# A change to a kernel

A Trainium2 kernel in raw Bass. Each change is traced through the code before it is run; then its result is given, and at the end why.

## The inputs

From the reference program:

~~~python
D_MODEL = 1024
BATCH = 1
SEQ = 256
DEPTH = 2
EPS = 1e-6
RET_HEADS = 4
RET_DK = 128
RET_DV = 128
RET_CHUNK = 128
ROPE_BASE = 10000.0
DA_PATTERNS = ((128, 1), (512, 4), (2048, 16))
DA_HEADS_PER_GROUP = 4
DA_HEADS = DA_HEADS_PER_GROUP * len(DA_PATTERNS)
DA_DH = 64
ML_HEADS = 4
ML_DK = 64
ML_DV = 128
ML_CHUNK = 128
ML_CONV = 4
D_FF = 2816
N_EXPERTS = 8
TOP_K = 2
D_FF_EXPERT = 3584
SPLIT_SIZES = (RET_HEADS * RET_DK, RET_HEADS * RET_DK, RET_HEADS * RET_DV, RET_HEADS * RET_DV,
               DA_HEADS * DA_DH, DA_HEADS * DA_DH, DA_HEADS * DA_DH,
               ML_HEADS * ML_DK, ML_HEADS * ML_DK, ML_HEADS * ML_DV, ML_HEADS * ML_DV, ML_HEADS, ML_HEADS,
               D_MODEL, D_MODEL, D_MODEL)
P_IN = sum(SPLIT_SIZES)
kernel_name = 'hybrid_gated_retention_dilattn_mlstm_moe'
_drawn_inputs = setup_inputs
def setup_inputs(seed: int = 0) -> dict:
    key = jax.random.key(seed)
    ks = jax.random.split(key, 24)
    f32 = jnp.float32
    def nrm(k, shape, scale):
        return jax.random.normal(k, shape, f32) * scale
    n_dense = (DEPTH + 1) // 2
    n_moe = DEPTH // 2
    ret_w = RET_HEADS * RET_DV
    da_out = DA_HEADS_PER_GROUP * DA_DH
    ml_w = ML_HEADS * ML_DV
    return {
        'x': nrm(ks[0], (BATCH, SEQ, D_MODEL), 1.0),
        'norm1_w': 1.0 + nrm(ks[1], (DEPTH, D_MODEL), 0.05),
        'w_in': nrm(ks[2], (DEPTH, D_MODEL, P_IN), D_MODEL ** -0.5),
        'ret_norm_w': 1.0 + nrm(ks[3], (DEPTH, ret_w), 0.05),
        'da_q_norm_w': 1.0 + nrm(ks[4], (DEPTH, DA_DH), 0.05),
        'da_k_norm_w': 1.0 + nrm(ks[5], (DEPTH, DA_DH), 0.05),
        'ml_conv_w': nrm(ks[6], (DEPTH, ML_CONV, 2 * ML_HEADS * ML_DK), ML_CONV ** -0.5),
        'ml_i_bias': nrm(ks[7], (DEPTH, ML_HEADS), 0.1),
        'ml_f_bias': jnp.linspace(3.0, 6.0, ML_HEADS, dtype=f32)[None, :] + nrm(ks[8], (DEPTH, ML_HEADS), 0.1),
        'ml_norm_w': 1.0 + nrm(ks[9], (DEPTH, ml_w), 0.05),
        'w_br_ret': nrm(ks[10], (DEPTH, ret_w, D_MODEL), ret_w ** -0.5),
        'w_br_da': nrm(ks[11], (DEPTH, da_out, D_MODEL), da_out ** -0.5),
        'w_br_ml': nrm(ks[12], (DEPTH, ml_w, D_MODEL), ml_w ** -0.5),
        'w_out': nrm(ks[13], (DEPTH, D_MODEL, D_MODEL), D_MODEL ** -0.5),
        'norm2_w': 1.0 + nrm(ks[14], (DEPTH, D_MODEL), 0.05),
        'ffn_w_gate': nrm(ks[15], (n_dense, D_MODEL, D_FF), D_MODEL ** -0.5),
        'ffn_w_up': nrm(ks[16], (n_dense, D_MODEL, D_FF), D_MODEL ** -0.5),
        'ffn_w_down': nrm(ks[17], (n_dense, D_FF, D_MODEL), D_FF ** -0.5),
        'moe_w_router': nrm(ks[18], (n_moe, D_MODEL, N_EXPERTS), D_MODEL ** -0.5),
        'moe_b_router': nrm(ks[19], (n_moe, N_EXPERTS), 0.01),
        'moe_w_gate': nrm(ks[20], (n_moe, N_EXPERTS, D_MODEL, D_FF_EXPERT), D_MODEL ** -0.5),
        'moe_w_up': nrm(ks[21], (n_moe, N_EXPERTS, D_MODEL, D_FF_EXPERT), D_MODEL ** -0.5),
        'moe_w_down': nrm(ks[22], (n_moe, N_EXPERTS, D_FF_EXPERT, D_MODEL), D_FF_EXPERT ** -0.5),
    }
def setup_inputs(seed=0):
    import zlib
    import numpy as np
    out = dict(_drawn_inputs(seed))
    spreads = {}
    factors = {'da_q_norm_w': 7.983, 'da_k_norm_w': 4.295, 'ml_i_bias': 64.0, 'moe_b_router': 3.716}
    for name, (base, spread) in spreads.items():
        noise = np.random.default_rng([zlib.crc32(name.encode()), seed]).standard_normal(out[name].shape)
        drawn = base * np.exp(spread * noise) if base else spread * noise
        out[name] = __import__('jax').numpy.asarray(drawn.astype(out[name].dtype))
    for name, factor in factors.items():
        out[name] = (out[name] * factor).astype(out[name].dtype)
    return out
~~~

## The kernel

This version passes the check below. Parts that the changes do not touch are left out, as marked.

~~~python
from contextlib import ExitStack
import math
import numpy as np
import concourse.bass as bass
from concourse import mybir
F32 = mybir.dt.float32
F32R = mybir.dt.float32r
I32 = mybir.dt.int32
ALU = mybir.AluOpType
ACT = mybir.ActivationFunctionType
AX = mybir.AxisListType.X
P = 128
D = 1024
KD = D // P
S = 256
TT = S // P
DEPTH = 2
EPS = 1e-6
RH, RDV = 4, 128
GROUPS = ((128, 1), (512, 4), (2048, 16))
NG = len(GROUPS)
GH, DH = 4, 64
NH = NG * GH
MH, MDK, MDV = 4, 64, 128
TAPS = 4
FF = 2816
NE, FE = 8, 3584
C = 512
SLOT = 4 * C
KH = KD // 2
BLK = 3 * P
GW = 32 + MH
IN_DV_END = 2048 + 3 * NH * DH
IN_QK = IN_DV_END
IN_MV = IN_QK + 2 * MH * MDK
IN_GATES = IN_MV + 2 * MH * MDV
IN_G = IN_GATES + 2 * MH
P_IN = IN_G + 3 * D
Z_RV, Z_RG, Z_DQ = 1024, 1536, 2048
# ... lines 40 to 46 stand in the diff
ROUND = 6
N_LOOP = 8
N_G = 6
A_SLOTS = 2 + 2 * N_LOOP + 6 + 2 * N_G + 2 + 1 + 2 + 4
F_CHUNKS = FF // C
F_SLOTS = 6 * (F_CHUNKS + 1)
E_CHUNKS = FE // C
E_SLOTS = 6 * E_CHUNKS
F_TILES = TT * (F_CHUNKS + 1)
# ... lines 56 to 59 left out
ITEMS = NE + EXTRA
E_LANES = tuple(s % 4 for s in range(4)) + tuple(s % 3 for s in range(6)) + tuple(s % 4 for s in range(E_SLOTS - 10))
E_HEAD, E_PAIR = 10, 2 * ROUND
CAP = P
CONST = {}
SMALL = {}
def _place(table, parts):
    at = 0
# ... lines 68 to 71 left out
N_CONST = _place(CONST, [("ident", P), ("rot", 2 * TT * 64), ("decay", RH * BLK), ("damask", NG * BLK),
# ... lines 73 to 76 left out
def build(nc, a):
    with ExitStack() as ctx:
# ... lines 79 to 82 left out
        def over(place, name, shape, dt, at=0):
            return nc.alloc_sbuf_tensor_at("sb_" + name, shape, dt, offset=home[place] + at)
        def sem(name):
            return ctx.enter_context(nc.semaphore(name))
        const = sb("const", [P, N_CONST])
# ... lines 88 to 95 left out
        ahi = sb("ahi", [P, 4, S], F32R)
        alo = sb("alo", [P, 4, S], F32R)
        w1 = sb("w1", [P, TT * D])
        w2 = sb("w2", [P, GH * BLK])
        w4a = sb("w4a", [P, 4, S + TAPS - 1])
        w4b = sb("w4b", [P, 4, S])
        rows = sb("rows", [MH, 3, S])
# ... lines 103 to 106 left out
        ps = ctx.enter_context(nc.psum_tensor("ps", [P, 8, 512], F32))
        tok_rows = nc.dram_tensor("tok_rows_dram", [S, D], F32).ap()
        out_rows = nc.dram_tensor("out_rows_dram", [ITEMS * P, D], F32).ap()
        table = nc.dram_tensor("table_dram", [ITEMS * P, 1], I32).ap()
# ... lines 111 to 116 stand in the diff
            return small[:, SMALL[name][0] + at:SMALL[name][0] + at + n]
        zf = z[:, :, :].rearrange("p t n -> p (t n)")
        ident, tri, ones, iota = con("ident"), con("tri"), con("ones"), con("iota")
        rot = con("rot").rearrange("p (t f d) -> p t f d", t=TT, f=2)
        decay = con("decay").rearrange("p (h n) -> p h n", h=RH)
        damask = con("damask").rearrange("p (g n) -> p g n", g=NG)
        mlmask = con("mlmask")
        def stat(at, n):
            return st[:, at:at + n]
        ss2, rstd2 = stat(0, 2), stat(2, 2)
# ... lines 127 to 129 left out
        mss, mrs, mden = stat(52, 8), stat(60, 8), stat(68, 8)
# ... lines 131 to 136 left out
        lg = stat(252, 16).rearrange("p (t n) -> p t n", t=TT)
        m1 = stat(268, 16).rearrange("p (t n) -> p t n", t=TT)
        m2 = stat(284, 16).rearrange("p (t n) -> p t n", t=TT)
        rt = stat(300, 16).rearrange("p (t n) -> p t n", t=TT)
        v12 = stat(316, 8).rearrange("p (t n) -> p t n", t=TT)
# ... lines 142 to 148 stand in the diff
        rtmp = stat(420, 16).rearrange("p (t n) -> p t n", t=TT)
        ssh = stat(436, 2 * TT).rearrange("p (h t) -> p h t", h=2)
# ... lines 151 to 155 left out
        w1t = w1[:, :].rearrange("p (t n) -> p t n", t=TT)
        big1 = w1[:, 0:TT * 512].rearrange("p (t n) -> p t n", t=TT)
        big2 = w1[:, TT * 512:].rearrange("p (t n) -> p t n", t=TT)
# ... lines 159 to 161 left out
        y_sb = z[:, :, Z_G:Z_G + D]
        act_sb = spare[:, 0:TT * C].rearrange("p (t n) -> p t n", t=TT)
# ... lines 164 to 174 stand in the diff
        raw_a = [sem(f"raw_a{i}") for i in range(RING_A)]
        raw_b = [sem(f"raw_b{i}") for i in range(RING_B)]
        hi_done = sem("hi_done")
        split = sem("split")
        narrow_hi, narrow_lo = sem("narrow_hi"), sem("narrow_lo")
        total_in, mean_ok, root_ok, half_ok = sem("total_in"), sem("mean_ok"), sem("root_ok"), sem("half_ok")
        used = sem("used")
        ident_in, consts_in, x_in, out_done = sem("ident_in"), sem("consts_in"), sem("x_in"), sem("out_done")
        dve_chain = sem("dve_chain")
        x_rest = sem("x_rest")
        x_half, y_half, tok_ok, table_in = sem("x_half"), sem("y_half"), sem("tok_ok"), sem("table_in")
        rstd_ok, diag_ok, rrow_mm = sem("rstd_ok"), sem("diag_ok"), sem("rrow_mm")
        ht_turned, ht_hi, ht_lo = sem("ht_turned"), sem("ht_hi"), sem("ht_lo")
        yt_turned = sem("yt_turned")
        conv_pad, conv_y, conv_act = (sem(n) for n in ("conv_pad", "conv_y", "conv_act"))
        z8_mm, row_abs, row_exp, row_ln, rows_ok = (
            sem(n) for n in ("z8_mm", "row_abs", "row_exp", "row_ln", "rows_ok"))
        col_t, col_sb, col_exp = sem("col_t"), sem("col_sb"), sem("col_exp")
        z_out, g_out = sem("z_out"), sem("g_out")
        rg_act, mo_act = sem("rg_act"), sem("mo_act")
        rot_step = sem("rot_step")
        rqk_t, rqk_sb, rsc_mm, rsc_sb, rpv_mm, rpv_sq, ro_out = (
            sem(n) for n in ("rqk_t", "rqk_sb", "rsc_mm", "rsc_sb", "rpv_mm", "rpv_sq", "ro_out"))
        dsq, dsum, dn_ok = sem("dsq"), sem("dsum"), sem("dn_ok")
        dqk_t, dqk_sb, dsc_mm, dsc_sb, dexp, dp_t, dp_sb, dpv_mm, dpv_sb = (
            sem(n) for n in ("dqk_t", "dqk_sb", "dsc_mm", "dsc_sb", "dexp", "dp_t", "dp_sb", "dpv_mm", "dpv_sb"))
        dln, dlse, dwt, do_out = sem("dln"), sem("dlse"), sem("dwt"), sem("do_out")
        msel_mm, mdw_in, mdw, msc_mm, msc_sb, mpv_mm, mh_sb, msq, mo_out = (
            sem(n) for n in ("msel_mm", "mdw_in", "mdw", "msc_mm", "msc_sb", "mpv_mm", "mh_sb", "msq", "mo_out"))
        ot_t, ot_hi, ot_lo, br_half, br_out = (sem(n) for n in ("ot_t", "ot_hi", "ot_lo", "br_half", "br_out"))
        sig_ok, x_end = sem("sig_ok"), sem("x_end")
        silu, a_ok, a_t, a_hi, a_lo, d_out = (sem(n) for n in ("silu", "a_ok", "a_t", "a_hi", "a_lo", "d_out"))
        lg_mm, lg_e, lg_d, sel_ok, cnt_mm, route_ok = (
            sem(n) for n in ("lg_mm", "lg_e", "lg_d", "sel_ok", "cnt_mm", "route_ok"))
        pick_ok, gather_mm, gt_hi, gt_lo, y_ok = (
# ... lines 210 to 218 stand in the diff
        def ordinal(layer, phase, s):
            return layer * (A_SLOTS if phase == "A" else F_SLOTS) + s
# ... lines 221 to 227 left out
        def wait_lo(eng, layer, phase, s, r=0):
            eng.wait_ge(split, number(layer, phase, s, r) + 1)
# ... lines 230 to 249 left out
        def e_lane(s):
            k = E_LANES[s % E_SLOTS]
            return (whi[:, k, :], wlo[:, k, :]) if k < RING_L else (whi4[:, :], wlo4[:, :])
# ... lines 253 to 256 left out
        def e_hi_of(act, s, r):
            act.wait_ge(raw_b[s % RING_B], (r + (F_SLOTS + s) // RING_B + 1) * 16)
            if 0 <= s < RING_L and isinstance(r, int):
                act.wait_ge(used, number(1, "B", s) + 1 - RING_L)
            elif s == RING_L and isinstance(r, int):
                wait_lo(act, 1, "A", A_SLOTS - 1)
            else:
                wait_used(act, 1, "B", e_freed(s), r)
            nc.scalar.activation(e_lane(s)[0], ringb[:, s % RING_B, :], ACT.Copy).then_inc(hi_done, 1)
        def e_lo_of(dve, s, r):
            hi, lo = e_lane(s)
            dve.wait_ge(hi_done, number(1, "B", s, r) + 1)
            nc.vector.tensor_tensor(lo, ringb[:, s % RING_B, :], hi.bitcast(F32), ALU.subtract).then_inc(split, 1)
        def wait_used(eng, layer, phase, s, r=0):
            eng.wait_ge(used, number(layer, phase, s, r) + 1)
        Q_HALF, Q_MV, Q_MO, Q_G = N_LOOP, N_LOOP + 1, N_LOOP + 2, N_LOOP + 3
        N_Q = Q_G + N_G
        S_BR = 2 + 2 * N_Q
        def chunk(q):
            if q < N_LOOP:
                return q * C, q * C, C
            if q == Q_HALF:
                return N_LOOP * C, N_LOOP * C, IN_DV_END - N_LOOP * C
            if q <= Q_MO:
                return IN_MV + (q - Q_MV) * C, Z_MV + (q - Q_MV) * C, C
            return IN_G + (q - Q_G) * C, Z_G + (q - Q_G) * C, C
        HALF = FF - F_CHUNKS * C
        def width(layer, phase, s):
            if phase == "A" and 2 <= s < S_BR:
                return KH * chunk((s - 2) // 2)[2]
# ... lines 287 to 291 left out
        def _(sp):
            def load(layer, phase, s, src, r=0, k=KH):
                wait_split(sp, layer, phase, s, r)
                size, sems, _ = ring(phase)
                dst = raw_slot(layer, phase, s)[:, 0:width(layer, phase, s)].rearrange("p (k n) -> p k n", k=k)
                sp.dma_start(dst, src).then_inc(sems[ordinal(layer, phase, s) % size], 16)
# ... lines 298 to 305 left out
            for layer in range(DEPTH):
# ... lines 307 to 351 left out
                else:
                    gu = [a[n][0].rearrange("e d f -> (e d) f") for n in ("moe_w_gate", "moe_w_up")]
                    wd = a["moe_w_down"][0].rearrange("e f d -> (e f) d")
                    def load_round(e, j):
# ... lines 356 to 367 left out
                        for h in range(2):
                            load(1, "B", E_SLOTS - 2 + h, from_d(h, e * FE + (E_CHUNKS - 1) * C),
                                 r=j * E_CHUNKS, k=2)
                    load_round(0, 0)
                    sp.wait_ge(route_ok, 1)
# ... lines 373 to 384 stand in the diff
        def _(pool):
            def split_narrow(src):
                pool.tensor_copy(nhi, src).then_inc(narrow_hi, 1)
                pool.wait_ge(narrow_hi, DEPTH + 1)
                pool.tensor_tensor(nlo, src, nhi.bitcast(F32), ALU.subtract).then_inc(narrow_lo, 1)
            def split_gates(layer):
                src = par("gates", layer * KD * 8, KD * 8).rearrange("p (k g) -> p k g", g=8)
# ... lines 392 to 395 left out
                at = (slice(0, MH), slice(32, GW))
# ... lines 397 to 438 left out
            def at_rows(ap):
                return bass.IndirectOffsetOnAxis(ap=ap, axis=0)
# ... lines 441 to 444 left out
            for c in range(2):
                for t in range(TT):
                    pool.indirect_dma_start(table, at_rows(table_row[c][t]), tok_id[t], None).then_inc(table_out, 16)
# ... lines 448 to 451 left out
            pool.wait_ge(rows_filled, (ITEMS - NE + 1) // TT * 16)
            pool.wait_ge(route_ok, 1)
            last = pool.value_load(eid[0:1, 14:15], min_val=NE - 1, max_val=ITEMS - 1)
            def wait_then(sem_, value):
                pool.wait_ge(sem_, value)
                pool.sem_inc(passed, 1)
            with pool.Fori(0, last) as j:
                wait_then(gather_mm, j * 2 + 2)
                pool.tensor_copy(idx_now, idx[:, bass.ds(j + 13, 1)]).then_inc(idx_ok, 1)
                wait_then(idx_ok, j + 1)
                pool.indirect_dma_start(tok, None, tok_rows, at_rows(idx_now)).then_inc(tok_in, 16)
                wait_then(y_ok, j + 1)
# ... lines 464 to 475 stand in the diff
            return 6 + b % 2 if n % 3 == 0 else 4 + b
# ... lines 477 to 479 left out
        def _(pe):
            def mm3(out, lh, ll, rh, rl, start, stop):
                nc.tensor.matmul(out, lh, rh, start=start, stop=False)
                nc.tensor.matmul(out, ll, rh, start=False, stop=False)
                return nc.tensor.matmul(out, lh, rl, start=False, stop=stop)
            def mm(out, l, r, start=True, stop=True):
                return nc.tensor.matmul(out, l, r, start=start, stop=stop)
            def turn(out, src):
                n = src.shape[0]
                return nc.tensor.transpose(out, src, ident[0:n, 0:n])
            def product(layer, phase, s, r, banks, lhs, rows0, first, last, n=C, k=KH, mid=None, ready=None):
                wait_lo(pe, layer, phase, s, r)
                ln = lane(layer, phase, s)
                hi = whi[:, ln, 0:k * n].rearrange("p (k n) -> p k n", k=k)
                lo = wlo[:, ln, 0:k * n].rearrange("p (k n) -> p k n", k=k)
# ... lines 495 to 519 left out
            for layer in range(DEPTH):
# ... lines 521 to 525 left out
                def conv_chunk(h):
# ... lines 527 to 529 left out
                    hi, lo = (w[:, lane(layer, "A", s), :].rearrange("p (k n) -> p k n", n=C) for w in (whi, wlo))
# ... lines 531 to 600 left out
                def weighted(bank0, src, vcol, width, m_of=None):
                    for h in range(4):
                        o = slice(h * width, (h + 1) * width)
                        v = [z[:, t, vcol + h * width:vcol + (h + 1) * width] for t in range(TT)]
                        mm(ps[:, bank0, o], src(h)[:, 0:P], v[0])
                        mm(ps[:, bank0 + 1, o], src(h)[:, P:S], v[0], stop=False)
                        m = mm(ps[:, bank0 + 1, o], src(h)[:, S:BLK], v[1], start=False)
                    return m
# ... lines 609 to 642 left out
                def da_out(g):
                    pe.wait_ge(dp_sb, layer * NG + g + 1)
                    weighted(6, lambda h: blkz[:, h // 2, h % 2, :], Z_DV + g * GH * DH, DH).then_inc(dpv_mm, 1)
# ... lines 646 to 650 left out
                def ml_scores():
# ... lines 652 to 654 left out
                    for h in range(MH):
                        r = slice(h % 2 * MDK, (h % 2 + 1) * MDK)
                        q, k = w4b[r, h // 2, :], w4b[r, 2 + h // 2, :]
                        mm(ps[:, 4 + h, 0:S], k[:, 0:P], q)
                        m = mm(ps[:, 4 + h, S:BLK], k[:, P:S], q[:, P:S])
                    m.then_inc(msc_mm, 1)
# ... lines 661 to 672 stand in the diff
                        for t in range(TT):
                            m = turn(ps[:, bank, kk * S + t * P:kk * S + (t + 1) * P],
# ... lines 675 to 694 left out
                def branch(slot, bank, lhs, mid=None):
                    product(layer, "A", S_BR + slot, 0, (bank, bank + 1), lhs, 0, True, True, mid=mid)
                def turn_y(half):
# ... lines 698 to 703 stand in the diff
                pe.wait_ge(mo_out, L)
                turn_out(3, 4, Z_MO)
# ... lines 706 to 711 left out
                hi, lo = (w[:, ln, :].rearrange("p (k n) -> p k n", k=2) for w in (whi, wlo))
# ... lines 713 to 738 left out
                if layer == 0:
# ... lines 740 to 762 left out
                    def f_last(s, t, h, lhs, rows0, k, first):
                        wait_lo(pe, 0, "B", s)
                        ln = lane(0, "B", s)
                        hi, lo = (w[:, ln, 0:k * C].rearrange("p (k n) -> p k n", k=k) for w in (whi, wlo))
# ... lines 767 to 832 left out
                def e_product(s, r, bank, item=None):
                    for h in range(2):
# ... lines 835 to 837 left out
                        hi, lo = (w.rearrange("p (k n) -> p k n", k=KH) for w in e_lane(s + h))
# ... lines 839 to 855 left out
                def e_down(s, n, r, h, at=0, first=False, last=False):
                    pe.wait_ge(a_lo, n + (F_TILES + 1))
                    wait_lo(pe, 1, "B", s + h, r)
                    hi, lo = (w.rearrange("p (k n) -> p k n", k=2) for w in e_lane(s + h))
                    for half in range(2):
                        for kk in range(2):
                            k = 2 * h + kk
                            m = mm3(ps[:, 3 + half, :], ahi[:, k, at:at + CAP], alo[:, k, at:at + CAP],
                                    hi[:, kk, half * C:(half + 1) * C], lo[:, kk, half * C:(half + 1) * C],
                                    first and k == 0, last and k == 3)
                    m.then_inc(used, 1)
                def gather():
                    pe.wait_ge(pick_ok, 1)
# ... lines 869 to 874 left out
                def turn_gathered(n):
                    pe.wait_ge(tok_in, n * 16)
                    for k in range(KD):
# ... lines 878 to 883 stand in the diff
                    e_up(2, n0, n0)
                    def e_round(s, n, r, first=False):
                        e_gate(s, n, r)
                        e_turn(n - 1)
                        e_up(s + 2, n, r)
# ... lines 889 to 895 stand in the diff
                    e_gate(s, n, n0)
                    e_turn(n - 1)
                    if more:
                        turn_gathered(j + 1)
                    e_up(s + 2, n, n0)
# ... lines 901 to 908 stand in the diff
                pe.wait_ge(route_ok, 1)
                last = pe.value_load(eid[0:1, 14:15], min_val=NE - 1, max_val=ITEMS - 1)
# ... lines 911 to 914 left out
        def _(act):
            def turned_hi(n, done, dcount, scale, banks):
                for b in banks:
                    act.wait_ge(done, dcount + b + 1)
                    for kk in range(2):
                        k = 2 * b + kk
                        src = ps[:, turn_bank(n, b), kk * S:(kk + 1) * S]
# ... lines 922 to 925 left out
            nc.scalar.activation(root[:, 0:1], root[:, 64:65], ACT.Copy).then_inc(table_in, 1)
            act.wait_ge(ident_in, 32)
            for layer in range(DEPTH):
# ... lines 929 to 1128 left out
                def e_hi(n, at=0):
                    act.wait_ge(a_t, n + (F_TILES + 1))
                    nc.scalar.activation(ahi[:, :, at:at + CAP], ps[:, 2, :].rearrange("p (k c) -> p k c", k=4),
                                         ACT.Copy).then_inc(a_hi, 1)
                def y_out(s, r, n):
                    wait_used(act, 1, "B", s, r)
                    act.wait_ge(rows_out, n * 16)
                    nc.scalar.activation(ysb[:, :], ps[:, 3:5, :].rearrange("p h n -> p (h n)"),
                                         ACT.Copy).then_inc(y_ok, 1)
                def e_round(s, n, r):
                    e_hi_of(act, s + 4, r)
                    e_hi(n - 1)
                    e_silu(s + 1, n, r)
                    e_hi_of(act, s + 5, r)
                def item(j):
                    n0 = j * E_CHUNKS
                    e_hi_of(act, 4, n0)
                    e_silu(1, n0, n0)
                    e_hi_of(act, 5, n0)
                    e_hi_of(act, 6, n0)
                    e_hi_of(act, 7, n0)
# ... lines 1150 to 1156 stand in the diff
                            for k in range(6, 10):
                                e_hi_of(act, s + k, i * 2 + n0)
                    s = E_SLOTS - 8
                    e_round(s, n0 + (E_CHUNKS - 1), n0)
                    e_hi_of(act, s + 6, n0)
                def edge(j):
                    n0 = j * E_CHUNKS + E_CHUNKS
                    wait_used(act, 1, "B", -5, n0)
                    gathered_hi(j + 1)
                    e_hi_of(act, -1, n0)
                    e_hi(n0 - 1, at=CAP)
                    for s in range(3):
                        e_hi_of(act, s, n0)
                    y_out(-1, n0, j)
                    e_hi_of(act, 3, n0)
# ... lines 1172 to 1175 left out
                last = act.value_load(eid[0:1, 14:15], min_val=NE - 1, max_val=ITEMS - 1)
                with act.Fori(0, last) as j:
                    edge(j)
                    item(j + 1)
# ... lines 1180 to 1186 stand in the diff
            chained = [0]
            def link(ins):
                chained[0] += 1
                ins.then_inc(dve_chain, 1)
                dve.wait_ge(dve_chain, chained[0])
# ... lines 1192 to 1203 left out
            def minus_hi(out, src, scale, hi):
                if scale is None:
                    return V.tensor_tensor(out, src, hi.bitcast(F32), ALU.subtract)
                return V.scalar_tensor_tensor(out=out, in0=src, scalar=scale, in1=hi.bitcast(F32),
                                              op0=ALU.mult, op1=ALU.subtract)
# ... lines 1209 to 1216 left out
            def wide(v, n):
                return v.unsqueeze(len(v.shape)).to_broadcast(list(v.shape) + [n])
            link(V.memset(w4a[:, :, :], 0.0))
            dve.wait_ge(ident_in, 32)
            for layer in range(DEPTH):
# ... lines 1222 to 1267 left out
                                       op1=ALU.max).then_inc(row_abs, 1)
                def z_copy(q, r=0):
# ... lines 1270 to 1277 stand in the diff
                if layer == 0:
                    dve.wait_ge(consts_in, 16)
# ... lines 1280 to 1337 left out
                V.tensor_tensor(blk2, ps[:, 4:8, 0:BLK], decay, ALU.mult).then_inc(rsc_sb, 1)
# ... lines 1339 to 1346 left out
                V.tensor_reduce(rss, big2.rearrange("p t (h d) -> p (t h) d", d=RDV), AX, ALU.add).then_inc(total_in, 1)
                lo_a(3 + 2 * Q_MO)
                wait_root(1)
                link(V.tensor_tensor(big2.rearrange("p t (h d) -> p t h d", d=RDV),
                                     ps[:, 4:6, :].rearrange("p t (h d) -> p t h d", d=RDV),
# ... lines 1352 to 1357 stand in the diff
                    dve.wait_ge(dsc_mm, layer * NG + g + 1)
                    for h in (slice(0, 2), slice(2, 4)):
# ... lines 1360 to 1404 left out
                over = dtmp.unsqueeze(1).to_broadcast([P, NG, 8])
# ... lines 1406 to 1429 left out
                V.tensor_tensor(og[0], og[0], og[2], ALU.add).then_inc(do_out, 1)
# ... lines 1431 to 1443 stand in the diff
                wait_root(2)
                big2h = big2.rearrange("p t (h d) -> p (t h) d", d=MDV)
                link(V.tensor_tensor(big2h, big2h, wide(mrs, MDV), ALU.mult))
                dve.wait_ge(mo_act, L)
                V.tensor_tensor(z[:, :, Z_MO:Z_G], big2, z[:, :, Z_MO:Z_G], ALU.mult).then_inc(mo_out, 1)
# ... lines 1449 to 1602 left out
                m.then_inc(pick_ok, 1)
# ... lines 1604 to 1610 left out
                def pick_sum(src, dst):
                    link(V.tensor_tensor_reduce(out=cnt, in0=selx, in1=src, scale=1.0, scalar=0.0, op0=ALU.mult,
                                                op1=ALU.add, accum_out=dst))
                for n in range(EXTRA):
# ... lines 1615 to 1623 stand in the diff
                    link(V.tensor_tensor(item_, pos, per_token(selx), ALU.mult))
                    link(V.tensor_tensor(item_, item_, per_token(iota[:, 0:NE]), ALU.add))
                    link(V.scalar_tensor_tensor(out=pos, in0=pos, scalar=-float(CAP), in1=posx, op0=ALU.mult,
                                                op1=ALU.add))
                    link(V.scalar_tensor_tensor(out=rowx, in0=item_, scalar=float(CAP), in1=pos, op0=ALU.mult,
                                                op1=ALU.add))
                    link(V.scalar_tensor_tensor(out=item_, in0=pos, scalar=float(ITEMS), in1=item_, op0=ALU.mult,
                                                op1=ALU.add))
                    link(V.scalar_tensor_tensor(out=low, in0=rt, scalar=-4096.0, in1=rowx, op0=ALU.mult, op1=ALU.add))
                    link(V.tensor_scalar(low, low, -1.0, None, ALU.mult))
# ... lines 1634 to 1639 stand in the diff
                        link(V.tensor_tensor(m2, rtmp, item_, ALU.mult))
                        link(V.tensor_reduce(slott[:, c, :], m2, AX, ALU.add))
                        link(V.tensor_tensor(rtmp, rtmp, gatex, ALU.mult))
# ... lines 1643 to 1648 stand in the diff
                    dve.wait_ge(a_t, n + F_TILES)
                    V.tensor_tensor(act_sb[:, 0, :], sil_sb[:, 0, :], ps[:, 1, :], ALU.mult).then_inc(a_ok, 1)
                def e_lo(n, at=0):
                    dve.wait_ge(a_hi, n + (F_TILES + 1))
                    minus_hi(alo[:, :, at:at + CAP], ps[:, 2, :].rearrange("p (k c) -> p k c", k=4), None,
                             ahi[:, :, at:at + CAP]).then_inc(a_lo, 1)
                def e_lo_tokens(j):
                    for k in range(KD):
                        if k % 4 == 0:
                            dve.wait_ge(gt_hi, j * 2 + k // 4 + 1)
                        m = minus_hi(hlo[:, k, 0:CAP], ps[:, 5 + k // 4, k % 4 * P:(k % 4 + 1) * P],
# ... lines 1660 to 1682 stand in the diff
                        for c in range(2):
                            s = E_HEAD + c * ROUND
# ... lines 1685 to 1690 stand in the diff
                    n0 = j * E_CHUNKS + E_CHUNKS
                    e_lo_tokens(j + 1)
                    e_lo(n0 - 1, at=CAP)
                    for s in range(-1, 2):
                        e_lo_of(dve, s, n0)
# ... lines 1696 to 1723 stand in the diff
    def put(name, v):
        lo, hi = CONST[name]
        c[:v.shape[0], lo:hi] = v.reshape(v.shape[0], -1)
    put("ident", np.eye(P, dtype=f))
    half = RDV // 2
# ... lines 1729 to 1735 left out
    decay = np.where(rel >= 0, np.exp(log_gamma[:, None, None] * np.maximum(rel, 0)), 0.0) * RDV ** -0.5
# ... lines 1737 to 1747 left out
def _small(w):
    s = np.zeros((P, N_SMALL), np.float32)
    def put(name, v):
        lo, hi = SMALL[name]
# ... lines 1752 to 1779 left out
~~~

## The check

Each version is built for the chip and then run in the instruction-level simulator with its race detector on. The run must end, and the outputs must be finite and agree with the reference within bounds. A version can fail by a data race, a semaphore race, a deadlock, NaN or inf, wrong values, a read of memory that it has not written, or a refusal by the build. The simulator fills memory that was never written with NaN and refuses most reads of bytes that still belong to an earlier tile.

## Change 1, to the kernel above

~~~diff
--- before.py
+++ after.py
@@ -40,7 +40,7 @@
 Z_DK = Z_DQ + NH * DH
 Z_DV = Z_DK + NH * DH
 Z_MV = IN_DV_END
-Z_MO = Z_MV + MH * MDV
+Z_MO = Z_MV + MH * (MDV + 1)
 Z_G = Z_MO + MH * MDV
 ZW = Z_G + 3 * D
 RING_A, RING_B, RING_L = 2, 6, 3
@@ -111,6 +111,9 @@
         whi4 = over("ringa", "whi4", [P, SLOT], F32R)
         wlo4 = over("ringa", "wlo4", [P, SLOT], F32R, at=4 * SLOT)
         ysb = over("w4a", "ysb", [P, D], F32)
+        yhi = over("w4a", "yhi", [P, D], F32R)
+        ylo = over("w4b", "ylo", [P, D], F32R)
+        spread = over("rows", "spread", [P, S], F32R)
         def con(name):
             return const[:, CONST[name][0]:CONST[name][1]]
         def par(name, at, n=1):
@@ -142,7 +145,7 @@
         posx = stat(324, 16).rearrange("p (t n) -> p t n", t=TT)
         gatex = stat(340, 16).rearrange("p (t n) -> p t n", t=TT)
         slotx, slotg, slott = (stat(c, 2 * TT).rearrange("p (c t) -> p c t", c=2) for c in (356, 360, 366))
-        tokf = stat(364, TT)
+        tokf, rest = stat(364, TT), stat(370, TT)
         cnt, big, rank = stat(372, 8), stat(380, 8), stat(388, 8)
         eidf = stat(396, 16)
         selx = stat(412, 8)
@@ -164,11 +167,15 @@
         sil_sb = spare[:, TT * C:2 * TT * C].rearrange("p (t n) -> p t n", t=TT)
         at = 2 * TT * C
         pick = spare[:, at:at + TT * CAP].rearrange("p (t n) -> p t n", t=TT)
+        at_decay = CONST["decay"][0]
+        rows_of = (w1t, const[:, at_decay:at_decay + TT * D].rearrange("p (t d) -> p t d", t=TT))
         slot_row = [[idx[:, c * TT + t:c * TT + t + 1] for t in range(TT)] for c in range(2)]
         tok_id = [idx[:, 2 * TT + t:2 * TT + t + 1] for t in range(TT)]
         table_row = [[idx[:, 6 + c * TT + t:7 + c * TT + t] for t in range(TT)] for c in range(2)]
         idx_now, idx_all = idx[:, 10:11], idx[:, 12:12 + ITEMS]
         tok = w1t[:, 0, :]
+        ml_value = z[:, :, Z_MV:Z_MO].rearrange("p t (h n) -> p t h n", n=MDV + 1)
+        ml_sum = ps[:, 4:8, 0:2 * (MDV + 1)].rearrange("p b (c n) -> p b c n", n=MDV + 1)
         nhi, nlo = (v[:, 0, 0:KD * NE] for v in (ahi, alo))
         ghi, glo = (v[:, 0:2, :].rearrange("p a n -> p (a n)")[:, 0:KD * GW].rearrange("p (k g) -> p k g", g=GW)
                     for v in (ahi, alo))
@@ -210,9 +217,9 @@
             sem(n) for n in ("pick_ok", "gather_mm", "gt_hi", "gt_lo", "y_ok"))
         table_clear, table_zero, table_out, table_rows, slots_ok, tok_stored = (
             sem(n) for n in ("table_clear", "table_zero", "table_out", "table_rows", "slots_ok", "tok_stored"))
-        idx_ok, tok_in, rows_filled, rows_out, last_out, low_in, low_ok, passed = (
-            sem(n) for n in ("idx_ok", "tok_in", "rows_filled", "rows_out", "last_out", "low_in", "low_ok", "passed"))
-        high_in = [sem(f"high_in{t}") for t in range(TT)]
+        idx_ok, tok_in, rows_filled, rows_out, passed, spread_t, spread_sb, y_part = (
+            sem(n) for n in ("idx_ok", "tok_in", "rows_filled", "rows_out", "passed", "spread_t", "spread_sb", "y_part"))
+        y_hi, y_lo, scat_mm, slot_in, row_sum = sem("y_hi"), sem("y_lo"), sem("scat_mm"), sem("slot_in"), sem("row_sum")
         def number(layer, phase, s, r=0):
             at = layer * (A_SLOTS + F_SLOTS) + (A_SLOTS if phase == "B" else 0) + s
             return r * ROUND + at
@@ -373,12 +380,10 @@
                     items = sp.value_load(eid[0:1, 15:16], min_val=NE, max_val=ITEMS)
                     with sp.Fori(1, items) as j:
                         load_round(sp.value_load(eid[0:1, bass.ds(j, 1)], min_val=0, max_val=NE - 1), j)
-            sp.wait_ge(y_ok, items)
-            sp.dma_start(out_rows[bass.ds(items * P - P, P), :], ysb[:, :]).then_inc(last_out, 16)
             dst = a["out"].rearrange("b (t p) d -> p (b t) d", p=P)
-            for t in range(TT):
-                for h in range(2):
-                    sp.wait_ge(x_end, 2 * t + h + 1)
+            for h in range(2):
+                for t in range(TT):
+                    sp.wait_ge(x_end, 2 * h + t + 1)
                     sp.dma_start(dst[:, t, h * C:(h + 1) * C], x[:, t, h * C:(h + 1) * C]).then_inc(out_done, 16)
             sp.wait_ge(out_done, 2 * TT * 16)
         @block.gpsimd
@@ -464,12 +469,10 @@
                 pool.dma_start(out_rows[bass.ds(j * P, P), :], ysb[:, :]).then_inc(rows_out, 16)
             wait_then(rows_out, last * 16)
             wait_then(gather_mm, last * 2 + 2)
-            for t in range(TT):
-                pool.indirect_dma_start(w1t[:, t, :], None, out_rows, at_rows(slot_row[0][t])).then_inc(low_in, 16)
-            pool.wait_ge(low_ok, 1)
-            pool.wait_ge(last_out, 16)
-            for t in range(TT):
-                pool.indirect_dma_start(w1t[:, t, :], None, out_rows, at_rows(slot_row[1][t])).then_inc(high_in[t], 16)
+            for c in range(2):
+                for t in range(TT):
+                    pool.indirect_dma_start(rows_of[c][:, t, :], None, out_rows,
+                                            at_rows(slot_row[c][t])).then_inc(slot_in, 16)
         def pair(q):
             return 4 - 2 * (q % 3) if q < N_LOOP else 2 * (q % 2)
         def turn_bank(n, b):
@@ -661,12 +664,12 @@
                 def ml_out():
                     pe.wait_ge(msc_sb, L)
                     s = lambda h: blkm[:, h // 2, h % 2, :]
-                    weighted(4, s, Z_MV, MDV)
-                    one = ones[:, 0:1]
                     for h in range(MH):
-                        mm(ps[:, 6, h:h + 1], s(h)[:, 0:P], one)
-                        mm(ps[:, 6, MH + h:MH + h + 1], s(h)[:, P:S], one, stop=False)
-                        m = mm(ps[:, 6, MH + h:MH + h + 1], s(h)[:, S:BLK], one, start=False)
+                        o = [ml_sum[:, 2 * t + h // 2, h % 2, :] for t in range(TT)]
+                        v = [ml_value[:, t, h, :] for t in range(TT)]
+                        mm(o[0], s(h)[:, 0:P], v[0])
+                        mm(o[1], s(h)[:, P:S], v[0], stop=False)
+                        m = mm(o[1], s(h)[:, S:BLK], v[1], start=False)
                     m.then_inc(mpv_mm, 1)
                 def turn_out(n, bank, col):
                     for kk in range(2):
@@ -698,6 +701,7 @@
                     pe.wait_ge(y_half, 2 * layer + half + 1)
                     turn_tokens(y_sb, 3 * layer + 1, yt_turned, (2 * half, 2 * half + 1))
                 pe.wait_ge(do_out, L)
+                pe.wait_ge(mh_sb, L)
                 turn_out(2, 7, Z_DQ)
                 pe.wait_ge(g_out, L * N_G - 1)
                 branch(0, 2, (ahi, alo))
@@ -878,6 +882,32 @@
                         m = turn(ps[:, 5 + k // 4, k % 4 * P:(k % 4 + 1) * P], tok[:, k * P:(k + 1) * P])
                         if k % KH == KH - 1:
                             m.then_inc(gather_mm, 1)
+                def turn_picks():
+                    pe.wait_ge(pick_ok, 2)
+                    for t in range(TT):
+                        m = turn(ps[:, 7, t * P:(t + 1) * P], pick[:, t, :])
+                    m.then_inc(spread_t, 1)
+                def e_down_last(s, n, r):
+                    pe.wait_ge(a_lo, n + (F_TILES + 1))
+                    for half in range(2):
+                        for h in range(2):
+                            if half == 0:
+                                wait_lo(pe, 1, "B", s + h, r)
+                            hi, lo = (w.rearrange("p (k n) -> p k n", k=2) for w in e_lane(s + h))
+                            for kk in range(2):
+                                k = 2 * h + kk
+                                m = mm3(ps[:, 3 + half, :], ahi[:, k, CAP:2 * CAP], alo[:, k, CAP:2 * CAP],
+                                        hi[:, kk, half * C:(half + 1) * C], lo[:, kk, half * C:(half + 1) * C],
+                                        False, k == 3)
+                        m.then_inc(y_part, 1)
+                def scatter():
+                    pe.wait_ge(spread_sb, 1)
+                    for k, bank in enumerate((5, 6, 7, 2)):
+                        if k % TT == 0:
+                            pe.wait_ge(y_lo, k // TT + 1)
+                        half, to = slice(k // TT * C, (k // TT + 1) * C), spread[:, k % TT * P:(k % TT + 1) * P]
+                        mm(ps[:, bank, :], to, yhi[:, half], stop=False)
+                        mm(ps[:, bank, :], to, ylo[:, half], start=False).then_inc(scat_mm, 1)
                 def item(j, more=True):
                     n0 = j * E_CHUNKS
                     e_gate(0, n0, n0, j)
@@ -889,7 +919,11 @@
                         for h in range(2):
                             e_down(s + 4, n - 1, r, h, first=first)
                     e_round(4, n0 + 1, n0, first=True)
-                    with pe.Fori(0, (E_CHUNKS - 3) // 2) as i:
+                    if isinstance(j, int):
+                        e_round(E_HEAD, n0 + 2, n0)
+                        turn_picks()
+                        e_round(E_HEAD + ROUND, n0 + 3, n0)
+                    with pe.Fori(1 if isinstance(j, int) else 0, (E_CHUNKS - 3) // 2) as i:
                         for c in range(2):
                             e_round(E_HEAD + c * ROUND, i * 2 + n0 + 2 + c, i * 2 + n0)
                     s, n = E_SLOTS - 8, n0 + (E_CHUNKS - 1)
@@ -901,8 +935,12 @@
                     e_down(s + 4, n - 1, n0, 0)
                     e_turn(n)
                     e_down(s + 4, n - 1, n0, 1)
-                    for h in range(2):
-                        e_down(s + 6, n, n0, h, at=CAP, last=True)
+                    if more:
+                        for h in range(2):
+                            e_down(s + 6, n, n0, h, at=CAP, last=True)
+                    else:
+                        e_down_last(s + 6, n, n0)
+                        scatter()
                 pe.wait_ge(tok_ok, TT)
                 gather()
                 item(0)
@@ -1150,7 +1188,15 @@
                     e_round(4, n0 + 1, n0)
                     for s in range(E_HEAD, E_HEAD + 4):
                         e_hi_of(act, s, n0)
-                    with act.Fori(0, (E_CHUNKS - 3) // 2) as i:
+                    if isinstance(j, int):
+                        for c in range(2):
+                            s = E_HEAD + c * ROUND
+                            e_round(s, n0 + 2 + c, n0)
+                            for k in range(6, 10):
+                                e_hi_of(act, s + k, n0)
+                        act.wait_ge(spread_t, 1)
+                        nc.scalar.activation(spread[:, :], ps[:, 7, 0:S], ACT.Copy).then_inc(spread_sb, 1)
+                    with act.Fori(1 if isinstance(j, int) else 0, (E_CHUNKS - 3) // 2) as i:
                         for c in range(2):
                             s = E_HEAD + c * ROUND
                             e_round(s, i * 2 + n0 + 2 + c, i * 2 + n0)
@@ -1180,7 +1226,10 @@
                 n1 = last * E_CHUNKS + E_CHUNKS
                 e_hi_of(act, -1, n1)
                 e_hi(n1 - 1, at=CAP)
-                y_out(-1, n1, last)
+                act.wait_ge(rows_out, last * 16)
+                for half in range(2):
+                    act.wait_ge(y_part, half + 1)
+                    nc.scalar.activation(yhi[:, half * C:(half + 1) * C], ps[:, 3 + half, :], ACT.Copy).then_inc(y_hi, 1)
         @block.vector
         def _(dve):
             V = nc.vector
@@ -1270,8 +1319,10 @@
                     wait_used(dve, layer, "A", 3 + 2 * q, r)
                     _, c, n = chunk(q)
                     for t in range(TT):
-                        dst = z[:, t, c:c + n] if isinstance(r, int) else z[:, t, bass.ds(r * (3 * C) + c, n)]
-                        m = V.tensor_scalar(dst, ps[:, pair(q) + t, 0:n], rstd2[:, t:t + 1], None, ALU.mult)
+                        dst, src = z[:, t, c:c + n], ps[:, pair(q) + t, 0:n]
+                        if q == Q_MV:
+                            dst, src = ml_value[:, t, :, 0:MDV], src.rearrange("p (h d) -> p h d", d=MDV)
+                        m = V.tensor_scalar(dst, src, rstd2[:, t:t + 1], None, ALU.mult)
                     m.then_inc(z_out, 1)
                 lo_a(5)
                 z_copy(0)
@@ -1352,6 +1403,7 @@
                                      wide(rrs.rearrange("p (t h) -> p t h", t=TT), RDV), ALU.mult))
                 dve.wait_ge(rg_act, L)
                 V.tensor_tensor(z[:, :, Z_RG:Z_DQ], big2, z[:, :, Z_RG:Z_DQ], ALU.mult).then_inc(ro_out, 1)
+                V.memset(ml_value[:, :, :, MDV:MDV + 1], 1.0)
                 z_copy(Q_MV)
                 lo_a(2 + 2 * Q_G)
                 def da_masked(g):
@@ -1431,13 +1483,13 @@
                 lo_a(3 + 2 * (Q_G + 5))
                 dve.wait_ge(mpv_mm, L)
                 dve.wait_ge(col_exp, L)
-                link(V.tensor_copy(mden, ps[:, 6, 0:8]))
+                mden2 = mden.rearrange("p (b c) -> p b c", c=2)
+                link(V.tensor_copy(mden2.unsqueeze(3), ml_sum[:, :, :, MDV:MDV + 1]))
                 link(V.scalar_tensor_tensor(out=mden, in0=mden, scalar=-1.0, in1=mden, op0=ALU.mult, op1=ALU.max))
                 link(V.tensor_tensor(mden, mden, emcol, ALU.max))
                 link(V.reciprocal(mden, mden))
-                V.tensor_tensor(big2.rearrange("p t (h d) -> p t h d", d=MDV),
-                                ps[:, 4:6, :].rearrange("p t (h d) -> p t h d", d=MDV),
-                                wide(mden.rearrange("p (t h) -> p t h", t=TT), MDV), ALU.mult).then_inc(mh_sb, 1)
+                V.tensor_tensor(big2.rearrange("p t (a c d) -> p (t a) c d", c=2, d=MDV), ml_sum[:, :, :, 0:MDV],
+                                wide(mden2, MDV), ALU.mult).then_inc(mh_sb, 1)
                 lo_a(S_BR)
                 dve.wait_ge(msq, L)
                 V.tensor_reduce(mss, w1[:, 0:TT * 512].rearrange("p (n d) -> p n d", d=MDV), AX, ALU.add).then_inc(total_in, 1)
@@ -1615,9 +1667,10 @@
                     second(n)
                     pick_sum(iota[:, 0:NE], eidf[:, NE + n:NE + n + 1])
                 V.tensor_copy(eid[:, :], eidf[0:1, :]).then_inc(route_ok, 1)
+                rowx, item_ = lg, m1
                 def slots():
                     per_token = lambda v: v.unsqueeze(1).to_broadcast([P, TT, NE])
-                    rowx, item_, pos, low = lg, m1, m2, m2
+                    pos, low = m2, m2
                     link(V.scalar_tensor_tensor(out=selx, in0=rank, scalar=float(NE - 1), in1=iota[:, 0:NE],
                                                 op0=ALU.add, op1=ALU.subtract))
                     link(V.tensor_scalar(pos, posx, float(CAP) - 0.5, None, ALU.is_gt))
@@ -1634,6 +1687,7 @@
                     link(V.tensor_reduce(slotx[:, 0, :], low, AX, ALU.max))
                     link(V.tensor_reduce(slotx[:, 1, :], rowx, AX, ALU.max))
                     link(V.tensor_scalar(slotx[:, 0, :], slotx[:, 0, :], -1.0, 4096.0, ALU.mult, ALU.add))
+                def slot_ids():
                     for c in range(2):
                         link(V.tensor_tensor(rtmp, rowx, slotx[:, c, :].unsqueeze(2).to_broadcast([P, TT, NE]),
                                              ALU.is_equal))
@@ -1643,6 +1697,14 @@
                         link(V.tensor_reduce(slotg[:, c, :], rtmp, AX, ALU.add))
                     V.tensor_copy(idx[:, 0:2 * TT], slotx.rearrange("p c t -> p (c t)"))
                     V.tensor_copy(idx[:, 6:6 + 2 * TT], slott.rearrange("p c t -> p (c t)")).then_inc(slots_ok, 1)
+                    link(V.tensor_scalar(tokf[:, 0:1], eidf[:, 14:15], float(CAP), None, ALU.mult))
+                    link(V.tensor_scalar(tokf, slotx[:, 1, :], tokf[:, 0:1], None, ALU.subtract))
+                    for t in range(TT):
+                        m = V.tensor_scalar(pick[:, t, :], iota, tokf[:, t:t + 1], None, ALU.is_equal)
+                    m.then_inc(pick_ok, 1)
+                    link(V.tensor_scalar(rest, tokf, -0.5, None, ALU.is_gt))
+                    link(V.tensor_scalar(rest, rest, -1.0, 1.0, ALU.mult, ALU.add))
+                    V.tensor_tensor(rest, rest, slotg[:, 1, :], ALU.mult)
                 def e_mult(s, n, r):
                     wait_used(dve, 1, "B", s, r)
                     dve.wait_ge(silu, n + (F_TILES + 1))
@@ -1660,23 +1722,30 @@
                                      par("norm2", KD + k), hhi[:, k, 0:CAP])
                         if k % 4 == 3:
                             m.then_inc(gt_lo, 1)
-                def add_rows(c, t, h):
-                    v = x[:, t, h * C:(h + 1) * C]
-                    return V.scalar_tensor_tensor(out=v, in0=w1t[:, t, h * C:(h + 1) * C], scalar=slotg[:, c, t:t + 1],
-                                                  in1=v, op0=ALU.mult, op1=ALU.add)
+                def add_rows(c):
+                    dve.wait_ge(slot_in, 2 * TT * 16)
+                    for t in range(TT):
+                        V.scalar_tensor_tensor(out=x[:, t, :], in0=rows_of[c][:, t, :],
+                                               scalar=rest[:, t:t + 1] if c else slotg[:, 0, t:t + 1],
+                                               in1=x[:, t, :], op0=ALU.mult, op1=ALU.add).then_inc(row_sum, 1)
                 def e_round(s, n, r):
                     e_lo_of(dve, s + 4, r)
                     e_lo(n - 1)
                     e_lo_of(dve, s + 5, r)
                     e_lo_of(dve, s + 6, r)
                     e_mult(s + 3, n, r)
-                def item(j):
+                def item(j, more=True):
                     n0 = j * E_CHUNKS
                     e_lo_of(dve, 4, n0)
+                    e_lo_of(dve, 5, n0)
                     e_mult(3, n0, n0)
-                    for s in range(5, 8):
+                    for s in range(6, 8):
                         e_lo_of(dve, s, n0)
+                    if isinstance(j, int):
+                        slots()
                     e_round(4, n0 + 1, n0)
+                    if isinstance(j, int):
+                        slot_ids()
                     for s in range(E_HEAD + 1, E_HEAD + 4):
                         e_lo_of(dve, s, n0)
                     with dve.Fori(0, (E_CHUNKS - 3) // 2) as i:
@@ -1685,6 +1754,8 @@
                             e_round(s, i * 2 + n0 + 2 + c, i * 2 + n0)
                             for k in range(7, 10):
                                 e_lo_of(dve, s + k, i * 2 + n0)
+                    if not more:
+                        add_rows(0)
                     s = E_SLOTS - 8
                     e_round(s, n0 + (E_CHUNKS - 1), n0)
                 def edge(j):
@@ -1696,28 +1767,31 @@
                     e_lo_of(dve, 2, n0)
                     e_lo_of(dve, 3, n0)
                 e_lo_tokens(0)
-                slots()
                 for s in range(2, 4):
                     e_lo_of(dve, s, 0)
                 item(0)
                 dve.wait_ge(route_ok, 1)
                 last = dve.value_load(eid[0:1, 14:15], min_val=NE - 1, max_val=ITEMS - 1)
-                with dve.Fori(0, last) as j:
-                    edge(j)
-                    item(j + 1)
+                with dve.Fori(1, last) as j:
+                    edge(j - 1)
+                    item(j)
+                edge(last - 1)
+                item(last, more=False)
                 n1 = last * E_CHUNKS + E_CHUNKS
                 e_lo(n1 - 1, at=CAP)
                 e_lo_of(dve, -1, n1)
-                dve.wait_ge(low_in, TT * 16)
-                for t in range(TT):
-                    for h in range(2):
-                        m = add_rows(0, t, h)
-                m.then_inc(low_ok, 1)
-                dve.wait_ge(low_ok, 1)
-                for t in range(TT):
-                    dve.wait_ge(high_in[t], 16)
-                    for h in range(2):
-                        add_rows(1, t, h).then_inc(x_end, 1)
+                dve.wait_ge(row_sum, TT)
+                add_rows(1)
+                for half in range(2):
+                    dve.wait_ge(y_hi, half + 1)
+                    cols = slice(half * C, (half + 1) * C)
+                    minus_hi(ylo[:, cols], ps[:, 3 + half, :], None, yhi[:, cols]).then_inc(y_lo, 1)
+                dve.wait_ge(row_sum, 2 * TT)
+                for k, bank in enumerate((5, 6, 7, 2)):
+                    dve.wait_ge(scat_mm, k + 1)
+                    v = x[:, k % TT, k // TT * C:(k // TT + 1) * C]
+                    V.scalar_tensor_tensor(out=v, in0=ps[:, bank, :], scalar=slotg[:, 1, k % TT:k % TT + 1], in1=v,
+                                           op0=ALU.mult, op1=ALU.add).then_inc(x_end, 1)
 def _constants():
     f = np.float32
     c = np.zeros((P, N_CONST), f)
~~~

### Trace

1. Hunks in order.
   - `Z_MO` moves by 4 columns, and `Z_G` and `ZW` move with it.
   - `yhi`, `ylo` and `spread` overlay w4a, w4b and rows.
   - `rest` takes stat columns 370-371. `rows_of` adds a second gather target inside `const`. `ml_value` and `ml_sum` are views with 129 columns per head.
   - Semaphores for the last output and the low/high gathers give way to spread, y_part, y_hi, y_lo, scat_mm, slot_in and row_sum.
   - SP loses the store of the last item, and `x_end` is counted half-major.
   - Pool issues all four gathers together.
   - PE: `ml_out` uses banks 4-7, and a wait on `mh_sb` precedes `turn_out(2, 7, ...)`. `turn_picks`, `e_down_last` and `scatter` are new, and trip 0 of item 0 is unrolled.
   - ACT: the same unroll, `spread`, and `yhi` by halves.
   - DVE: `z_copy` special-cases `Q_MV`, a ones memset, new denominators, `slots` split in two, `add_rows` by whole rows, and the last item peeled.

2. Columns of z. `IN_DV_END` = 2048 + 3·768 = 4352 = `Z_MV`. `Z_MO` was 4864 and is now 4352 + 516 = 4868. `Z_G` is 5380. `ml_value` covers 4352..4867: head 3 has values 4739..4866 and its one at 4867.

3. Does every producer follow the move? `z_copy` does for `Q_MV`. For `Q_MO` the column comes from `return IN_MV + (q - Q_MV) * C, Z_MV + (q - Q_MV) * C, C`, which is untouched. With q = Q_MO this gives 4352 + 512 = 4864, not 4868. `Q_G` uses `Z_G` and stays right. The consumers use names: `z[:, :, Z_MO:Z_G]` is 4868..5379, and `turn_out(3, 4, Z_MO)` starts at 4868.

4. Who writes the MO chunk? DVE waits on `mo_act`, so ACT produces it, in lines left out. No printed ACT line names `Z_MO`. If that producer takes its column from `chunk`, it writes 4864..5375. Columns 5376..5379 then have no writer: the DA chunks end at 4352 and the gates start at 5380. The multiply giving `mo_out` reads `Z_MO:Z_G`, these four columns included. Columns 4864..4867 would also hit head 3's last values and its one, beside the DVE memset and `z_copy(Q_MV)`, with no printed wait between. Only an explicit destination would avoid this. The mismatch stays open as the chief suspect.

5. `ml_out` in PSUM. Head h, tile t goes to bank 4 + 2t + h//2 at column 129·(h%2), at most 258 of 512 columns. In bank 6, head 0 starts and finishes before head 1's `start` clears the bank's bits, so no open group loses a partial sum. Scores in banks 4-7 are released by `msc_sb`. `turn_out(2, 7, ...)` now needs bank 7 evacuated, and the new `pe.wait_ge(mh_sb, L)` does that. DVE reaches `mh_sb` after `do_out` and `mpv_mm`, both earlier than that PE wait, so no printed cycle exists.

6. Denominators: `mden2` (b, c) has flat index 2(2t + h//2) + h%2 = 4t + h, the old order. The multiply is [P,4,2,128] with one PSUM input, within the one-PSUM-input limit the Trainium skill gives for VectorE.

7. Overlays. `yhi` takes 4096 B of w4a's 4·259·4 = 4144. `ylo` takes 4096 of 4096. `spread` takes 1024 of 3072. `yhi` overwrites `ysb`, and `act.wait_ge(rows_out, last * 16)` covers all `last` stores from it. `rows_of[1]` needs 2048 columns, and decay plus damask give 1536 + 1152 = 2688. Their readers precede `route_ok`, on which Pool waits.

8. Does gathering the last item's rows read unwritten DRAM, now that SP's store is gone? Pool waits on `rows_filled` for `(ITEMS - NE + 1) // TT * 16`, a count matching a fill of items NE-1 upward, and `last` is at least NE-1. The fill lines are left out. If they cover those rows, `rest` = 0 multiplies finite data.

9. Item 0. With E_CHUNKS = 7 the loop has 2 trips; trip 0 is unrolled with r = n0 on PE and ACT and the loop restarts at 1, so indices agree. DVE keeps its whole loop. `pick_ok` reaches 2 in `slot_ids`, after DVE's round for n = 1; PE waits for it after the round for n = 2, and ACT waits `spread_t` after n = 3. No cycle. `e_lo_of(5)` moved ahead of `e_mult(3)`: lane 1 is freed by slot 1, before slot 3 is needed, so it cannot block.

10. Values kept between `slots` and `slot_ids`: `rowx` and `item_` lie in stat 252..283, which rounds do not use. `rest` at 370-371 lies between `slott` (366-369) and `cnt` (372).

11. Tail. `slot_in` must reach 64, four DMAs of 16. Pool needs `rows_out` for item last-1 and the last turned tokens, all from before or in `edge(last-1)`, so `add_rows(0)` is reachable. A token's last-item row is its maximum, hence slot 1, and a negative `tokf` matches no iota.

12. Last down product: bank 3 finishes, then `y_part` 1. ACT reads it, then DVE after `y_hi`, so the two readers never share a bank. Scatter's banks 5, 6 and 2 have earlier DVE reads ordered before `y_lo`, and bank 7 is covered by `spread_sb`. `x_end` = 2h + t + 1 matches the k order of DVE. `row_sum` 2·TT orders `add_rows` before the last adds.

13. Weighing. The MoE tail closes except for the unseen fill. The stale `chunk` column against the moved `Z_MO` does not close. A producer using it would leave four output-gate columns at their NaN fill on every schedule. The overwrite at 4864..4867 would depend on timing and ranks second. The forecast is NaN in the mLSTM output, with real doubt because the ACT writer is left out.

Verdict before the run: it produces NaN or inf (chance of passing: 42 in 100).

### Result

The version failed with a data race.

~~~text
RaceCondition: Single-core race (core 0)
WRITE(sb_z) without proper synchronization with prior op WRITE(sb_z) which is DVE instruction #121, but this WRITE is only synchronized with DVE instructions through #120.
Prior Instruction I-7572 : DVE Memset out=[dt.float32@sb_z_set+4480:[[16904, 128], [8452, 2], [129, 4]]] mode=Const constant=1065353216 
Current Instruction I-7587 : DVE TensorScalarPtr wait:S[used]>=24 out=[dt.float32@sb_z_set+4864:[[16904, 128], [1, 512]]] in=[dt.float32@ps_set:[[4096, 128], [1, 512]], dt.float32@sb_st_set+2:[[448, 128], [1, 1]]] op0=AluOpType.mult reverse0=False op1=AluOpType.bypass reverse1=False apply_transpose=False is_tensor_scalar_addr=False is_scalar_tensor_tensor=False is_tensor_tensor_scan=False negate_second_output=False 
~~~

## Trying a fix

Steps 3 and 4 found it; the writer is DVE's `z_copy(Q_MO)`. I-7587 starts at 4864, not 4868, and covers 4867, the last one of memset I-7572 (4480 + 3·129). The moved `Z_MO` set it off; `chunk` must supply that column for every user.

~~~diff
--- before.py
+++ after.py
@@ -286,5 +286,5 @@
                 return N_LOOP * C, N_LOOP * C, IN_DV_END - N_LOOP * C
             if q <= Q_MO:
-                return IN_MV + (q - Q_MV) * C, Z_MV + (q - Q_MV) * C, C
+                return IN_MV + (q - Q_MV) * C, (Z_MV, Z_MO)[q - Q_MV], C
             return IN_G + (q - Q_G) * C, Z_G + (q - Q_G) * C, C
         HALF = FF - F_CHUNKS * C
~~~

The output-gate copy now covers 4868..5379, exactly `Z_MO:Z_G`: it misses the ones at 4480, 4609, 4738 and 4867 and leaves no gate column unwritten. Input columns, counts and the space total stay as they were. The risk is a second fault hidden behind this early stop, in the new MoE tail or in the left-out row fill; the printed waits there close, so a pass is likelier than not. Chance of passing: 80 in 100.

The patched version passed the check.

The pass confirms that the gate copy and the ones no longer overlap; the patched version was not run on a chip. The patch cures the fault by moving the destination to the named column, and adds no wait. Nothing of the change is given up: each value head keeps its 129 columns. The printed code shows no other place to mend, since `Q_MV` has its own destination and `Q_G` already uses `Z_G`.

## Why change 1 failed

The message supplies the rule: two overlapping DVE writes need synchronization, even though they are on one engine. Before the change `MH * MDV` equalled `C`, so the sum in `chunk` and `Z_MO` agreed and the two chunks were disjoint. By the code alone a chip would be harmed: even with the writes in order, gate data replaces head 3's last three values and its one, and the multiply that gives `mo_out` reads `Z_MO:Z_G`, four columns off the copy.

The trace in hindsight. Step 4 went wrong. It carried on the stale column from step 3 and even gave the collision at 4867, but it said "DVE waits on `mo_act`, so ACT produces it, in lines left out." That a wait on `mo_act` names the producer of the raw chunk was assumed. `z_copy` is printed: its `tensor_scalar` on DVE writes `z[:, t, c:c + n]` with c from `chunk(q)`, and only `Q_MV` gets another destination. The call for `Q_MO` stands in lines left out; the message identifies it by the output at 4864 and by the wait on `used` for 24, which is 3 + 2·10 + 1. Taking it as the writer makes both writers DVE instructions, and the printed memset carries no `then_inc`.

Step 13 then ranked the overwrite second as something that "would depend on timing". The missing order does not depend on the schedule, and the copy comes before the multiply that gives `mo_out`. So the race is met before that multiply.

The suspicion about the unwritten columns is sound: before the multiply that gives `mo_out`, no printed write covers columns 5376 to 5379 in layer 0. A failure from them was not seen, since the race stopped the run first. The patched version does not leave them unwritten, because its copy ends at 5379.

To carry over. When a layout constant such as `Z_MO` moves, look for reads and writes that recompute the old offset from a neighbour and a stride, and test their ranges against the other accesses, including unsignalled writes on the same engine.
